# A change to a kernel

A Trainium2 kernel in raw Bass. Each change is traced through the code before it is run; then its result is given, and at the end why.

## The inputs

From the reference program:

~~~python
D_MODEL = 1024
BATCH = 1
SEQ = 128
DEPTH = 2
DEC_BATCH = 1
DEC_SEQ = 256
PAST_LEN = 128
GRID_W = 64
N_ATTN_LAYERS = (DEPTH + 1) // 2
N_FOURIER_LAYERS = DEPTH // 2
HEAD_DIM = 64
ATTN_WIDTH = D_MODEL // 2
N_HEADS = ATTN_WIDTH // HEAD_DIM
N_KV_HEADS = N_HEADS // 4
KV_GROUPS = N_HEADS // N_KV_HEADS
KV_WIDTH = N_KV_HEADS * HEAD_DIM
WINDOW = 128
Q_BLOCK = 128
POOL_WINDOWS = (2, 4, 8, 16)
POOL_GROUPS = len(POOL_WINDOWS)
POOL_WIDTH = D_MODEL // 2
POOL_GROUP_DIM = POOL_WIDTH // POOL_GROUPS
MIX_IN_A = ATTN_WIDTH + 2 * KV_WIDTH + POOL_WIDTH
MIX_OUT_A = ATTN_WIDTH + POOL_WIDTH
FOURIER_GROUPS = 4
FOURIER_WIDTH = D_MODEL
FOURIER_GROUP_DIM = FOURIER_WIDTH // FOURIER_GROUPS
N_EXPERT_GROUPS = 4
EXPERTS_PER_GROUP = 4
N_EXPERTS = N_EXPERT_GROUPS * EXPERTS_PER_GROUP
TOP_K = 2
D_EXPERT = D_MODEL // 2
ROPE_THETA = 10000.0
EPS = 1e-6
NEG = -1e30
kernel_name = "hybrid_dit_window_pool_fourier_hmoe_step"
~~~

The reference program's inputs, by name, type and shape:

~~~text
x_prompt: float32 [1, 128, 1024]
x_sample: float32 [1, 256, 1024]
cache_k: float32 [1, 1, 128, 2, 64]
cache_v: float32 [1, 1, 128, 2, 64]
c: float32 [1, 1024]
c_ctx: float32 [1024]
ada_w: float32 [2, 1024, 6144]
ada_b: float32 [2, 6144]
norm_mix: float32 [2, 1024]
norm_ffn: float32 [2, 1024]
a_w_in: float32 [1, 1024, 1280]
a_q_norm: float32 [1, 64]
a_k_norm: float32 [1, 64]
a_sink: float32 [1, 8]
pool_w: float32 [1, 4, 128, 128]
pool_scale: float32 [1, 512]
a_w_out: float32 [1, 1024, 1024]
f_w_in: float32 [1, 1024, 1024]
f_w_out: float32 [1, 1024, 1024]
router_g_w: float32 [2, 1024, 4]
router_g_b: float32 [2, 4]
router_e_w: float32 [2, 1024, 16]
router_e_b: float32 [2, 16]
moe_w1: float32 [2, 16, 1024, 512]
moe_w3: float32 [2, 16, 1024, 512]
moe_w2: float32 [2, 16, 512, 1024]
~~~

## The kernel

This version passes the check below. Parts that the changes do not touch are left out, as marked.

~~~python
from contextlib import ExitStack
import concourse.bass as bass
from concourse import mybir
import numpy as np
F32 = mybir.dt.float32
F32R = mybir.dt.float32r
BF16 = mybir.dt.bfloat16
I32 = mybir.dt.int32
ALU = mybir.AluOpType
ACT = mybir.ActivationFunctionType
AX = mybir.AxisListType
P = 128
D = 1024
KT = D // P
L = 2
# ... lines 16 to 18 left out
NT = TOK // P
# ... lines 20 to 30 left out
NE = 16
NG = 4
EPG = 4
DE = 512
FC = DE // P
FG = 4
FD = D // FG
HALF = 512
BLK = 64
PAIRS = 2 * TOK
NPAIR = NE // 2
# ... lines 42 to 44 left out
END_PARTS = [(0, HALF), (HALF, HALF + HALF // 2), (HALF + HALF // 2, D)]
# ... lines 46 to 51 left out
NS = 7
SLOT = KT * HALF
# ... lines 54 to 84 left out
    half, nf = HD // 2, HD // 4
# ... lines 86 to 144 left out
class Turns:
# ... lines 146 to 148 left out
        self.last = {}
        self.of = {}
    def fill(self, key, who, bank=None, whole=True):
# ... lines 152 to 154 left out
        before = None
        if bank in self.last:
            _, _, who0, k0, _ = self.of[self.last[bank]]
            assert k0 is not None
            before = (who0, k0)
        self.of[key] = [bank, None, who, None, before]
        self.last[bank] = key
# ... lines 162 to 177 left out
        self.last = {}
def plan():
# ... lines 180 to 195 left out
    def norm(s, *tiles, step=t.add):
        for t_ in tiles:
            for q in range(2):
                step(("norm", s, t_, q), "dve" if q else "act")
    def project(l):
        for hh in range(2):
# ... lines 202 to 289 left out
    def values(i, half, between=None):
# ... lines 291 to 346 left out
def build(nc, x_prompt, x_sample, cache_k, cache_v, ada_w,
# ... lines 348 to 363 left out
    N_WIN = [1, 5, 6]
# ... lines 365 to 377 left out
    with ctx:
# ... lines 379 to 390 left out
        def sem(name):
            return ctx.enter_context(nc.semaphore(name))
        ring = sb("ring", [P, NS, SLOT])
# ... lines 394 to 400 left out
        before_bf, ones_bf = (sb(f"{k}_bf", [P, P], BF16)[:, :] for k in ("before", "ones"))
# ... lines 402 to 461 left out
        aT = zone(FC * 2 * BLK).rearrange("p (k s) -> p k s", k=FC)
# ... lines 463 to 469 left out
        h_low = sb_over("h_low", [P, NT, D], F32R, "h")
        high_in = NT * QUAD
        assert high_in + 2 * D + HIGH_SPLIT <= N_ATT
        h_high = [sb_over(f"h_high{t}", [P, D], F32R, "special", high_in + t * D) for t in range(2)]
        h_high.append(sb_over("h_high2", [P, HIGH_SPLIT], F32R, "special", high_in + 2 * D))
        h_high.append(sb_over("h_high3", [P, D - HIGH_SPLIT], F32R, "Z", high_at))
# ... lines 476 to 480 left out
        def high_pieces(t, hh):
            cuts = [HALF * hh, HALF * (hh + 1)]
            if t == NT - 1 and cuts[0] < HIGH_SPLIT < cuts[1]:
                cuts.insert(1, HIGH_SPLIT)
            return list(zip(cuts[:-1], cuts[1:]))
        assert start["ckT_in"] == start["pool_ws"] + 4 * NPG * P and start["cv"] == start["ckT_in"] + 4 * KVW
        Sel = sb_over("Sel", [P, NT, QUAD], F32R, "pool_ws")
        scratch = special[:, 0:D]
# ... lines 489 to 521 left out
        ys = sb_over("ys", [P, 2, D], F32R, "T")
        Cs = sb_over("Cs", [P, 2, TOK], F32R, "T", 2 * D)
        wg = sb_over("wg", [P, D], F32, "T", D)
# ... lines 525 to 535 left out
        banks = [ctx.enter_context(nc.psum_tensor(f"bank{i}", [P, HALF], F32)) for i in range(8)]
        psA, psH = banks[0:2]
        psX, psD, psK = banks[2:4], banks[4:6], banks[6:8]
        psB = [*psK, *psX, psH, psK[0]]
        psB_end = [*psK, psX[1], psH, psX[0], *psD, *psK]
# ... lines 541 to 546 stand in the diff
        special_in = sem("special_in")
        full = sem("full")
        act_emptied = sem("act_emptied")
        dve_emptied = sem("dve_emptied")
        emptied = {"act": act_emptied, "dve": dve_emptied}
# ... lines 552 to 571 left out
        x_ready = sem("x_ready")
# ... lines 573 to 578 left out
        out_done = sem("out_done")
        kv_out_done = sem("kv_out_done")
        steps = ("sel_ready",
# ... lines 582 to 585 left out
                 "up_full",
# ... lines 587 to 597 left out
                 "back_out")
        pairs = [{k: sem(f"{k}_{l}") for k in steps} for l in range(L)]
        overs = [{k: sem(f"over_{k}_{l}") for k in steps + ("weights", "done")} for l in range(L)]
        block = ctx.enter_context(nc.Block())
        def expert_item(n):
            for l in range(L):
                if 0 <= n - n_exp[l] < 3 * NE:
                    return l, (n - n_exp[l]) // 6, (n - n_exp[l]) % 6
        def late_count(n):
            return 16 * sum(expert_item(i) is not None for i in range(n % NS, n + 1, NS))
        def last_use(n, half=1):
            if expert_item(n):
                l, p, m = expert_item(n)
                if m < 4:
                    return pairs[l]["up_full" if half else "up_half"], 2 * p + m // 2 + 1
                return pairs[l]["down_full"], 2 * p + half + 1 + (p == NPAIR - 1 and half)
            for m in range(len(ADA)):
                if ada_at(m) == n:
                    return full, turn[("ada", m)][1]
            for c, m in enumerate(N_WIN):
                if m == n:
                    return full, turn[("z", c, NT - 1)][1]
            for first, keys in ((N_WOUT, [("out", 0, c, NT - 1) for c in range(2)]),
                                (N_FIN, [("uT", 4 * c + 3) for c in range(2)]),
                                (N_FOUT, [("out", 1, c, NT - 1) for c in range(2)])):
                if first <= n < first + len(keys):
                    return full, turn[keys[n - first]][1]
        def read_turn(n):
            return turn[("gate", n, 1) if ADA[n][1] in GATE_CHUNKS else ("adaT", n)]
        def stage_bank(key, e):
            bank, n, who, k, before = turn[key]
            taken[who] += 1
            assert k == taken[who], "an engine empties its banks in the plan's order"
            e.wait_ge(full, n)
            return banks[bank]
        taken = {"act": 0, "dve": 0}
        loads = {small_in: 0, params_in: 0}
# ... lines 635 to 640 stand in the diff
                if n >= NS:
                    sp.wait_ge(*last_use(n - NS))
                sp.dma_start(ring[:, n % NS, 0:src.shape[1]], src).then_inc(arrived[n % NS], 16)
            def parameters():
                for l in range(L):
                    small_load(sp, router_w[:, l, :, 0:NG], router_g_w[l].rearrange("(k p) n -> p k n", p=P), params_in)
                    small_load(sp, router_w[:, l, :, NG:NG + NE], router_e_w[l].rearrange("(k p) n -> p k n", p=P), params_in)
                    small_load(sp, router_b[0:NG, l:l + 1], router_g_b[l:l + 1, :].rearrange("a n -> n a"), params_in)
                    small_load(sp, router_b[NG:NG + NE, l:l + 1], router_e_b[l:l + 1, :].rearrange("a n -> n a"), params_in)
                small_load(sp, sink_in[:, :], a_sink[0:1, :].to_broadcast([P, NH]), params_in)
                small_load(sp, qk_gain[:, 0, :], a_q_norm[0:1, :].to_broadcast([P, HD]), params_in)
                small_load(sp, qk_gain[:, 1, :], a_k_norm[0:1, :].to_broadcast([P, HD]), params_in)
                small_load(sp, pool_ws[:, :, :], pool_w[0].rearrange("g c d -> c g d"), params_in)
                small_load(sp, ckT_in[:, :], cache_k[0, 0].rearrange("s h d -> s (h d)"), params_in)
                small_load(sp, cv[:, :], cache_v[0, 0].rearrange("s h d -> s (h d)"), params_in)
                sp.dma_start(special[:, 0:N_ATT], att_const).then_inc(special_in, 16)
            small_load(sp, rows[:, :], row_in[0:N_ROWS, :], small_in)
            small_load(sp, brows[:, :], row_in[N_ROWS:N_ROWS + N_BROWS, :], small_in)
            small_load(sp, cst[:, :], const, small_in)
            def z_part(j):
                w = KT * W_IN_COLS[0] // 4
                landed = z_weights[j] if j < 3 else arrived[N_WIN[0]]
                sp.dma_start(ring[:, N_WIN[0], w * j:w * (j + 1)], w_in_items[0][:, w * j:w * (j + 1)]).then_inc(landed, 16)
            sp.dma_start(ring[:, 0, 0:SLOT // 2], before0[0][:, 0:SLOT // 2]).then_inc(ada_first, 16)
            sp.dma_start(ring[:, 0, SLOT // 2:], before0[0][:, SLOT // 2:]).then_inc(arrived[0], 16)
            z_part(0)
            for t in range(1, NT):
                sp.dma_start(x[:, t, :], x_sample[0, (t - 1) * P:t * P, :]).then_inc(x_in[t], 16)
            for j in range(1, 4):
                weights(j + 1, before0[j + 1])
                z_part(j)
            for n, src in enumerate(before0):
                if n > 4:
                    weights(n, src)
                if n == NS - 1:
                    sp.wait_ge(zeroed, 1)
                    parameters()
            for l in range(L):
                n0, s, o = n_exp[l], pairs[l], overs[l]
# ... lines 680 to 691 stand in the diff
                        expert(2 * p + u, 6 * p + k, w)
                sp.wait_ge(plan_ready, l + 1)
                blocks = sp.value_load(plan_i[0:1, NOV:NOV + 1], min_val=0, max_val=NOV)
                with sp.If(blocks > 0):
                    with sp.Fori(0, NOV) as j:
                        with sp.If(j < blocks):
                            sp.wait_ge(s["down_full"], 2 * (NPAIR - 1))
                            sp.wait_ge(o["done"], j + 1)
                            ex = sp.value_load(plan_i[0:1, bass.ds(j, 1)], min_val=0, max_val=NE - 1)
                            for m, w in enumerate((moe_w1, moe_w3, moe_w2)):
                                sp.dma_start(ring[:, m, :], w[l, bass.ds(ex, 1), :, :].rearrange("a p n -> p (a n)"))\
# ... lines 703 to 715 stand in the diff
            gp.memset(router_w[:, :, :, :], 0.0)
            gp.memset(router_b[:, :], 0.0)
            gp.memset(cond[:, :, :], 0.0).then_inc(zeroed, 1)
            gp.wait_ge(kv_out_ready, 1)
# ... lines 720 to 722 left out
        def _(act):
# ... lines 724 to 726 left out
            def rms(s, t):
                if s == 0:
                    act.wait_ge(x_in[t], 16)
                else:
                    act.wait_ge(x_ready, NT * (s - 1) + t + 1)
                act.activation(h[:, t, :], x[:, t, :], ACT.Square, accum_out=stat[:, 0, t:t + 1])
                act.drain()
                act.activation(stat[:, 1, t:t + 1], stat[:, 0, t:t + 1], ACT.Sqrt, scale=1.0 / D, bias=con("eps"))\
# ... lines 735 to 740 left out
            def ada_read(n):
                l, cc = ADA[n]
                if cc in GATE_CHUNKS:
                    s = 2 * l + (cc >= 10)
                    if s > 0:
                        act.wait_ge(x_ready, NT * s)
                    for k in range(2):
                        b = stage_bank(("gate", n, k), act)
                        emptied_inc(act.activation(gate_b[:, k, HALF * (cc % 2):HALF * (cc % 2 + 1)], b[:, :], ACT.Copy))
            def ada(n0, n1):
                for n in range(n0, n1):
                    ada_product(n)
                    if n > n0:
                        ada_read(n - 1)
                ada_read(n1 - 1)
            def affine(s, t):
                l, f = s // 2, s % 2
                act.wait_ge(affine_ready, 4 * (s + 1))
                b = stage_bank(("norm", s, t, 0), act)
# ... lines 760 to 764 left out
            def first_affine(j, t):
                key = ("norm", 0, t, j // 2)
# ... lines 767 to 874 left out
            def moe(l):
                def silu(s, p):
                    act.wait_ge(s["up_full"], 2 * p + 1)
# ... lines 878 to 883 left out
                def hidden_cols(s, p):
                    act.wait_ge(s["mid_full"], p + 1)
                    act.activation(aT, psA[:, :].rearrange("p (k s) -> p k s", k=FC), ACT.Copy).then_inc(s["act_cols"], 1)
# ... lines 887 to 890 left out
                def pair(s, p, b):
                    silu(s, p)
                    comb_copy(s, p, b, 2 * BLK)
                    hidden_cols(s, p)
                s, o = pairs[l], overs[l]
# ... lines 896 to 899 left out
                for p in range(NPAIR - 1):
                    pair(s, p, p % 2)
                    down_high(s, p, 2 * BLK)
                act.wait_ge(plan_ready, l + 1)
                blocks = act.value_load(plan_i[0:1, NOV:NOV + 1], min_val=0, max_val=NOV)
                with act.If(blocks > 0):
                    with act.Fori(0, NOV) as j:
                        with act.If(j < blocks):
                            act.wait_ge(o["up_full"], 2 * j + 1)
                            act.activation(sil, psA[:, :], ACT.Silu).then_inc(o["silu_out"], 1)
                            comb_copy(o, j, 0, BLK)
                            hidden_cols(o, j)
                            down_high(o, j, BLK)
                pair(s, NPAIR - 1, 1)
                down_high(s, NPAIR - 1, 2 * BLK, END_PARTS)
            for l in range(L):
# ... lines 916 to 957 left out
                ada_product(n + 1)
                ada_read(n)
                ada_read(n + 1)
                moe(l)
# ... lines 962 to 967 stand in the diff
                dve.drain()
            def emptied_inc(ins):
                ins.then_inc(dve_emptied, 1)
            def bc(ap, *shape):
                return ap.to_broadcast([P, *shape])
            def norm(s, t):
                dve.wait_ge(rms_ready, NT * s + t + 1)
                dve.reciprocal(stat[:, 0, t:t + 1], stat[:, 1, t:t + 1])
                settle()
                dve.tensor_scalar(h[:, t, :], x[:, t, :], stat[:, 0, t:t + 1], None, ALU.mult).then_inc(normed, 1)
            def affine(s, t):
                l, f = s // 2, s % 2
                b = stage_bank(("norm", s, t, 1), dve)
# ... lines 981 to 986 left out
            def first_affine(j, t):
                key = ("norm", 0, t, j // 2)
# ... lines 989 to 1014 left out
            def ada(n0, n1):
                for n in range(n0, n1):
                    ada_read(n)
            def low_part(l, i):
                for hh in range(2):
                    dve.wait_ge(h_high_out, 2 * NT * l + 2 * i + hh + 1)
                    b = stage_bank(("tokens", l, i, hh), dve)
                    for a, e in high_pieces(i, hh):
                        last = dve.tensor_tensor(h_low[:, i, a:e], b[:, a - HALF * hh:e - HALF * hh], high(i, a, e), ALU.subtract)
                    emptied_inc(last)
            def gated_add(l):
                dve.wait_ge(act_emptied, turn[("gate", MIX_GATE[l] + 1, 1)][3])
                for hh in range(2):
                    for i in range(NT):
                        b = stage_bank(("out", l, hh, i), dve)
                        cs = slice(HALF * hh, HALF * (hh + 1))
                        n = NT * hh + i
                        gated = scratch[:, HALF * (n % 2):HALF * (n % 2 + 1)]
                        emptied_inc(dve.tensor_tensor(gated, b[:, :], gate_b[:, min(i, 1), cs], ALU.mult))
                        settle()
                        last = dve.tensor_tensor(x[:, i, cs], x[:, i, cs], gated, ALU.add)
                        if hh == 1:
                            last.then_inc(x_ready, 1)
# ... lines 1038 to 1162 left out
            def moe(l):
# ... lines 1164 to 1168 left out
                def hidden(s, p):
                    dve.wait_ge(s["silu_out"], p + 1)
                    dve.wait_ge(s["up_full"], 2 * p + 2)
# ... lines 1172 to 1192 left out
                def add_back(s, p, out):
                    for n in range(2 * NT):
                        dve.wait_ge(s["back_full"], p * (2 * NT) + (n + 1))
                        a = x[:, n // 2, HALF * (n % 2):HALF * (n % 2 + 1)]
                        dve.tensor_tensor(a, a, out[n][:, :], ALU.add).then_inc(s["back_out"], 1)
                    settle()
                def last_back(n, i):
                    a, e = END_PARTS[n]
                    j = NT * n + i
                    dve.wait_ge(s["back_full"], (NPAIR - 1) * 2 * NT + j + 1)
                    dve.tensor_tensor(x[:, i, a:e], x[:, i, a:e], psB_end[j][:, 0:e - a], ALU.add)\
                       .then_inc(s["back_out"], 1)
                def end_part(op, n):
                    op(s, NPAIR - 1, 2 * BLK, n, *END_PARTS[n])
                def pair(s, p, b):
                    q, half = p // 2, p % 2
                    if 0 < p < NPAIR - 1:
                        down_parts(s, p - 1, 2 * BLK)
# ... lines 1211 to 1220 left out
                    weights_and_gates(s, p, b, 2 * BLK)
# ... lines 1222 to 1224 left out
                s, o = pairs[l], overs[l]
                dve.sem_inc(o["done"], 1)
                dve.wait_ge(s["gathered"], 4)
                dve.wait_ge(act_emptied, turn[("gate", LAST_GATE[l] + 1, 1)][3])
                for p in range(NPAIR - 1):
                    pair(s, p, p % 2)
                down_parts(s, NPAIR - 2, 2 * BLK)
                dve.wait_ge(plan_ready, l + 1)
                blocks = dve.value_load(plan_i[0:1, NOV:NOV + 1], min_val=0, max_val=NOV)
                with dve.If(blocks > 0):
                    add_back(o, 0, 3 * psK)
                    with dve.Fori(0, NOV) as j:
                        with dve.If(j < blocks):
                            one_hot(o, BLK)
                            settle()
                            weighted(o, BLK)
                            dve.wait_ge(o["gathered"], j + 1)
                            dve.tensor_copy(xT[:, 0, :, 0:BLK], psX[0][:, :].rearrange("p (k s) -> p k s", k=KT))\
                               .then_inc(o["x_cols"], 1)
                            dve.wait_ge(o["silu_out"], j + 1)
                            dve.wait_ge(o["up_full"], 2 * j + 2)
                            dve.tensor_tensor(a_s, sil, psH[:, :], ALU.mult).then_inc(o["prod_out"], 1)
                            weights_and_gates(o, j, 0, BLK)
                            down_parts(o, j, BLK)
                            add_back(o, j + 1, 3 * psK)
                            dve.drain().then_inc(o["done"], 1)
                    dve.memset(Cs[:, 0, :].bitcast(F32), 0.0)
                dve.drain().then_inc(sums_ready, 1)
                pair(s, NPAIR - 1, 1)
# ... lines 1254 to 1260 left out
                end_part(gated_part, 2)
                last_back(0, 2)
                end_part(low_part_of, 2)
                for i in range(NT):
# ... lines 1265 to 1274 stand in the diff
            dve.tensor_copy(ones_bf, con("ones"))
            dve.memset(Ms[:, NT, :], 0.0)
            b = stage_bank("rows", dve)
            dve.wait_ge(zeroed, 1)
            dve.tensor_copy(colv[:, :], b[:, 0:N_ROWS])
            dve.tensor_copy(bcol[:, :], b[:, P:P + N_BROWS])
            for k, r in enumerate((R_CCTX, R_C)):
                last = dve.tensor_copy(cond[:, :, k], b[:, 2 * P + r:2 * P + r + KT])
            emptied_inc(last)
            norm(0, 0)
            ada_read(0)
            first_affine(0, 0)
            norm(0, 1)
            norm(0, 2)
# ... lines 1289 to 1293 left out
            for cc in range(len(W_IN_COLS)):
                for i in range(NT):
                    if turn[("z", cc, i)][2] == "dve":
                        b = stage_bank(("z", cc, i), dve)
                        w, a = W_IN_COLS[cc], sum(W_IN_COLS[:cc])
# ... lines 1299 to 1426 left out
        def _(pe):
            def begin(key):
                bank, n, who, k, before = turn[key]
                if before is not None:
                    pe.wait_ge(emptied[before[0]], before[1])
# ... lines 1432 to 1435 left out
            def item(n, w=HALF):
                pe.wait_ge(arrived[n % NS], 16 * (n // NS + 1))
# ... lines 1438 to 1480 left out
            def norm(s, *tiles):
                for t in tiles:
                    pe.wait_ge(normed, NT * s + t + 1)
                    for q in range(2):
                        b = begin(("norm", s, t, q))
                        for k in range(4):
                            j = 4 * q + k
                            last = pe.transpose(b[:, k * P:(k + 1) * P], h[:, t, j * P:(j + 1) * P], ident)
                        last.then_inc(full, 1)
# ... lines 1490 to 1521 left out
            def route(l):
                pe.wait_ge(params_in, loads[params_in])
                logits = begin(("logits", l))
                for t in range(NT):
# ... lines 1526 to 1528 left out
                    for k in range(KT):
                        q = k % 4
                        cs = slice(t * P, (t + 1) * P)
                        last = pe.matmul(logits[32 * q:32 * q + 32, cs], router_w[:, l, k, :], T[:, k, cs],
                                         start=(k < 4), stop=(k >= 4), skip_group_check=True)
# ... lines 1534 to 1547 left out
                pe.matmul(b[:, 0:(NT + 1) * NE], before_bf, Ms.rearrange("p t e -> p (t e)"),
                          start=True, stop=False, skip_group_check=True)
                for t in range(NT):
                    later = NT - t
                    last = pe.matmul(b[:, (t + 1) * NE:(NT + 1) * NE], ones_bf,
                                     Ms[:, t, :].unsqueeze(1).to_broadcast([P, later, NE]),
                                     start=False, stop=(t == NT - 1), skip_group_check=True)
# ... lines 1555 to 1557 left out
            def moe(l):
                s, o = pairs[l], overs[l]
                n0 = n_exp[l]
                for who, k in of_gather[l]:
                    pe.wait_ge(emptied[who], k)
                def first_gather():
                    for t in range(NT):
                        pe.wait_ge(s["sel_ready"], t + 1)
                        for part in range(2):
                            if (t, part) == (NT - 1, 1):
                                pe.wait_ge(dve_emptied, turn[("tokens", l, NT - 1, 1)][3])
                            for k in range(2):
                                rows_ = (high(t, k * P, (k + 1) * P), h_low[:, t, k * P:(k + 1) * P])[part]
                                last = pe.matmul(psX[0][:, k * QUAD:(k + 1) * QUAD], rows_, Sel[:, t, 0:QUAD],
                                                 start=(t + part + k == 0), stop=(t == NT - 1 and part == 1),
                                                 skip_group_check=True)
                    last.then_inc(s["gathered"], 1)
                def gather(s, out, k0, k1, w):
                    for k in range(k0, k1):
                        for t in range(NT):
                            for part in range(2):
                                rows_ = (high(t, k * P, (k + 1) * P), h_low[:, t, k * P:(k + 1) * P])[part]
                                last = pe.matmul(out[:, (k - k0) * w:(k - k0 + 1) * w], rows_, Sel[:, t, 0:w],
                                                 start=(t == 0 and part == 0), stop=(t == NT - 1 and part == 1))
# ... lines 1582 to 1589 left out
                def up_part(out, b, s0, ws, k0, k1):
                    for k in range(k0, k1):
                        for u, w in enumerate(ws):
                            last = pe.matmul(out[BLK * u:BLK * (u + 1), :], xT[:, b, k, s0 + BLK * u:s0 + BLK * (u + 1)],
                                             w[:, k, :], start=(k == 0), stop=(k == KT - 1), skip_group_check=True)
                    return last
                def middle(s):
                    for k in range(FC):
                        last = pe.transpose(psA[:, k * P:(k + 1) * P], a_s[:, k * P:(k + 1) * P], ident)
                    last.then_inc(s["mid_full"], 1)
                def combine_rows(s, s0, w):
# ... lines 1601 to 1611 stand in the diff
                        last = pe.matmul(bank[:, 0:e - a], Cs[0:w, b, t * P:(t + 1) * P], ys[0:w, part, a:e],
                                         start=(part == 0), stop=(part == 1))
                    last.then_inc(s["back_full"], 1)
                def back(s, n, b, w, bank):
                    hh = n % 2
                    back_columns(s, n // 2, HALF * hh, HALF * (hh + 1), b, w, bank)
                def pair(p):
                    q, half, b = p // 2, p % 2, p % 2
                    first, last, late = p == 0, p == NPAIR - 1, p >= NPAIR - 2
                    added = (p - 1) * (2 * NT)
                    def arrive(k, half):
                        for n in (n0 + 6 * p + k, n0 + 6 * p + k + 1):
                            if half:
# ... lines 1625 to 1636 stand in the diff
                            pe.wait_ge(s["x_cols"], 4)
                            up_part(out, q % 2, s0, weights(k), KT - 2, KT).then_inc(s["up_full"], 1)
                        else:
                            up_part(out, q % 2, s0, weights(k), KT // 2, KT).then_inc(s["up_full"], 1)
                    def backs(n0, n1):
                        for n in range(n0, n1):
# ... lines 1643 to 1647 left out
                            if n == 2 and not late:
# ... lines 1649 to 1651 left out
                            if n == 5:
                                pe.wait_ge(s["back_out"], added + 1)
                            back(s, n, 1 - b, 2 * BLK, psB[n])
# ... lines 1655 to 1658 left out
                    s0 = 2 * BLK * half
# ... lines 1660 to 1662 left out
                    if p >= 2:
                        pe.wait_ge(s["back_out"], added)
                    combine_rows(s, s0, 2 * BLK)
                    if not late:
# ... lines 1667 to 1670 left out
                    if not late and not first:
                        gather_step(4 * (q + 1) + 2 * half + 1)
                    if not first:
                        backs(0, 2)
                    pe.wait_ge(s["prod_out"], p + 1)
                    middle(s)
                    if first:
                        gather_step(4 * (q + 1) + 2 * half + 1)
                    else:
# ... lines 1680 to 1686 stand in the diff
                            j = NT * n + t
                            if j > 6:
                                pe.wait_ge(s["back_out"], (NPAIR - 1) * 2 * NT + j - 6)
                            back_columns(s, t, *END_PARTS[n], 1, 2 * BLK, psB_end[j])
                    arrive(4, 0)
                    for k in range(FC):
                        done = down(k, 0, ws, 0, HALF)
                    done.then_inc(s["down_full"], 1)
                    arrive(4, 1)
                    if not last:
                        for k in range(FC):
                            done = down(k, 1, ws, HALF, D)
                        done.then_inc(s["down_full"], 1)
                        return
                    pe.wait_ge(s["comb_out"], NPAIR)
                    for k in range(FC):
                        done = down(k, 1, ws, *END_PARTS[1])
                    done.then_inc(s["down_full"], 1)
                    pe.wait_ge(s["back_out"], (NPAIR - 1) * 2 * NT)
# ... lines 1706 to 1711 stand in the diff
                    last_backs(2)
                first_gather()
                for n in range(1, 4):
                    gather_step(n)
                pe.wait_ge(act_emptied, marks[l]["act"])
                pe.wait_ge(dve_emptied, marks[l]["dve"])
                for p in range(NPAIR - 1):
# ... lines 1719 to 1721 left out
                with pe.If(blocks > 0):
                    pe.wait_ge(s["comb_out"], NPAIR - 1)
                    pe.wait_ge(s["down_out"], 2 * (NPAIR - 1))
                    pe.wait_ge(s["back_out"], (NPAIR - 2) * 2 * NT)
                    pe.wait_ge(s["act_cols"], NPAIR - 1)
                    for n in range(2 * NT):
                        if n >= 2:
                            pe.wait_ge(o["back_out"], n - 1)
                        back(o, n, 0, 2 * BLK, psK[n % 2])
                    with pe.Fori(0, NOV) as j:
                        with pe.If(j < blocks):
                            pe.wait_ge(o["sel_ready"], j * NT + NT)
# ... lines 1734 to 1740 stand in the diff
                            pe.wait_ge(o["prod_out"], j + 1)
                            middle(o)
                            combine_rows(o, 0, BLK)
# ... lines 1744 to 1750 stand in the diff
                            for n in range(2 * NT):
                                pe.wait_ge(o["back_out"], j * (2 * NT) + (2 * NT + n - 1))
                                back(o, n, 0, BLK, psK[n % 2])
                pair(NPAIR - 1)
            pe.wait_ge(zeros_ready, 1)
            for _ in range(3):
                pe.matmul(banks[7][:, :], zeros[:, 0:P], zeros[:, P:P + HALF], start=True, stop=True)
# ... lines 1758 to 1764 left out
            for _ in range(2):
                pe.matmul(banks[7][:, 0:HALF // 2], zeros[:, 0:P], zeros[:, P:P + HALF // 2], start=True, stop=True)
            def norm_part(i, q):
                pe.wait_ge(normed, i + 1)
                b = begin(("norm", 0, i, q))
# ... lines 1770 to 1772 left out
            def z_part(j, i):
                if j < 3:
                    pe.wait_ge(z_weights[j], 16)
                    w = ring[:, N_WIN[0], :].rearrange("p (k n) -> p k n", k=KT)
                else:
                    w = item(N_WIN[0], W_IN_COLS[0])
# ... lines 1779 to 1787 left out
            def keep_warm(n, w=HALF):
# ... lines 1789 to 1792 left out
            keep_warm(1, HALF // 2)
# ... lines 1794 to 1813 left out
            for cc in range(1, len(W_IN_COLS)):
                wd = W_IN_COLS[cc]
                w = item(N_WIN[cc], wd)
# ... lines 1817 to 1830 left out
            for g in range(NPG):
                b = begin(("pool", g))
                cs = slice(U0 + g * P, U0 + (g + 1) * P)
# ... lines 1834 to 1947 left out
            for g in range(FG):
                done_by(("uT", 2 * g))
                for i in range(NT):
                    b = begin(("v", i, g))
                    sums, differences = (uT[:, 2 * g + n, i * P:(i + 1) * P] for n in range(2))
                    pe.matmul(b[:, 0:FH + 1], sums, four("sums"), start=True, stop=False, skip_group_check=True)
                    pe.matmul(b[:, 1 + FH // 2:1 + FH], differences, four("odd"), start=False, stop=True, skip_group_check=True)
# ... lines 1955 to 1957 left out
            def along_tokens(out, g, a, e, part):
                pe.matmul(out[:, 0:SEQ], v[:, 0, g, a:e], four("time_ctx")[:, part * SEQ:(part + 1) * SEQ],
                          start=True, stop=True, skip_group_check=True)
                for q in range(2):
                    last = pe.matmul(out[:, SEQ:TOK], v[:, 1 + q, g, a:e], tl[:, q, part, :],
                                     start=(q == 0), stop=(q == 1), skip_group_check=True)
# ... lines 1964 to 1974 left out
NAMES = ["x_prompt", "x_sample", "cache_k", "cache_v", "c", "c_ctx", "ada_w", "ada_b", "norm_mix",
         "norm_ffn", "a_w_in", "a_q_norm", "a_k_norm", "a_sink", "pool_w", "pool_scale", "a_w_out",
         "f_w_in", "f_w_out", "router_g_w", "router_g_b", "router_e_w", "router_e_b", "moe_w1",
         "moe_w3", "moe_w2"]
def kernel(**inputs):
# ... lines 1980 to 1985 left out
    heads = arrays["a_w_out"][:, 0:AW].reshape(1, NKV, NH // NKV, HD, D).transpose(0, 2, 1, 3, 4)
    arrays["a_w_out"] = np.concatenate([heads.reshape(1, AW, D), arrays["a_w_out"][:, AW:]], 1)
    arrays["f_w_in"] = np.ascontiguousarray(arrays["f_w_in"][:, :, slot_order(FEATURE_SLOTS)])
    arrays["f_w_out"] = np.ascontiguousarray(arrays["f_w_out"][:, slot_order(FREQ_SLOTS), :])
    def by_partition(w, widths):
        k = w.shape[-2] // P
        out, at = [], 0
        for n in widths:
            b = w[..., at:at + n].reshape(*w.shape[:-2], k, P, n)
            out.append(np.ascontiguousarray(np.swapaxes(b, -3, -2)).reshape(*w.shape[:-2], P, k * n))
            at += n
        return out
    w = arrays["ada_w"].reshape(L, D, 2, 3, KT, P)
    turned = np.stack([w[:, :, :, 0], w[:, :, :, 1]], -2).reshape(L, D, 2, 2 * D)
    arrays["ada_w"] = np.concatenate([turned, w[:, :, :, 2].reshape(L, D, 2, D)], -1).reshape(L, D, 6 * D)
    arrays["ada_w"] = np.stack(by_partition(arrays["ada_w"], [HALF] * ADA_C), 1)
# ... lines 2002 to 2008 stand in the diff
    for name, columns in (("const", constant_columns()), ("att_const", attention_columns()),
                          ("four_const", fourier_columns())):
        arrays[name] = np.concatenate([np.asarray(v, np.float32) for v in columns.values()], 1)
    for name, a in arrays.items():
        args.append(nc.dram_tensor(f"in_{name}", a.shape, F32, kind="ExternalInput").ap())
    outs = {"y_prompt": (1, SEQ, D), "y_sample": (1, DEC, D),
            "new_cache_k": (1, 1, SEQ, NKV, HD), "new_cache_v": (1, 1, SEQ, NKV, HD)}
    for name, shape in outs.items():
        args.append(nc.dram_tensor(name, shape, F32, kind="ExternalOutput").ap())
    build(nc, *args)
    got = run_bass_kernel_spmd(nc, [{f"in_{k}": a for k, a in arrays.items()}], core_ids=[0]).results[0]
    return tuple(got[name] for name in outs)
~~~

## The check

Each version is built for the chip and then run in the instruction-level simulator with its race detector on. The run must end, and the outputs must be finite and agree with the reference within bounds. A version can fail by a data race, a semaphore race, a deadlock, NaN or inf, wrong values, a read of memory that it has not written, or a refusal by the build. The simulator fills memory that was never written with NaN and refuses most reads of bytes that still belong to an earlier tile.

## Change 1, to the kernel above

~~~diff
--- before.py
+++ after.py
@@ -541,6 +541,7 @@
         end_banks = [*psD, psA]
         arrived = [sem(f"arrived{i}") for i in range(NS)]
         arrived_late = [sem(f"arrived_late{i}") for i in range(NS)]
+        arrived_end = [sem(f"arrived_end{i}") for i in range(4)]
         small_in = sem("small_in")
         params_in = sem("params_in")
         x_in = [sem(f"x_in{t}") for t in range(NT)]
@@ -635,6 +636,10 @@
         def small_load(e, dst, src, which):
             loads[which] += 16
             e.dma_start(dst, src).then_inc(which, 16)
+        def store_tokens(e, i, a, b, backs):
+            e.wait_ge(pairs[L - 1]["back_out"], (NPAIR - 1) * 2 * NT + backs)
+            dst = y_prompt[0] if i == 0 else y_sample[0, (i - 1) * P:i * P, :]
+            e.dma_start(dst[:, a:b], x[:, i, a:b]).then_inc(out_done, 16)
         @block.sync
         def _(sp):
             def weights(n, src):
@@ -680,12 +685,15 @@
                 if l == 1:
                     for n, src in enumerate(before1):
                         weights(N_MIX1 + n, src)
+                def expert_words(e, k, w, half, a, b, landed=None):
+                    n = n0 + k
+                    sp.wait_ge(*last_use(n - NS, half))
+                    if landed is None:
+                        landed = (arrived, arrived_late)[half][n % NS]
+                    sp.dma_start(ring[:, n % NS, a:b], w[l, e, :, a:b]).then_inc(landed, 16)
                 def expert(e, k, w):
-                    n = n0 + k
-                    for half, landed in enumerate((arrived, arrived_late)):
-                        sp.wait_ge(*last_use(n - NS, half))
-                        cs = slice(SLOT // 2 * half, SLOT // 2 * (half + 1))
-                        sp.dma_start(ring[:, n % NS, cs], w[l, e, :, cs]).then_inc(landed[n % NS], 16)
+                    for half in range(2):
+                        expert_words(e, k, w, half, SLOT // 2 * half, SLOT // 2 * (half + 1))
                 items = [(0, moe_w1), (1, moe_w1), (0, moe_w3), (1, moe_w3), (0, moe_w2), (1, moe_w2)]
                 for p in range(NPAIR - 1):
                     for k, (u, w) in enumerate(items):
@@ -703,13 +711,20 @@
                                   .then_inc(o["weights"], 16)
                 sp.wait_ge(o["done"], blocks + 1)
                 p = NPAIR - 1
-                for k, (u, w) in enumerate(items):
-                    expert(2 * p + u, 6 * p + k, w)
+                cuts = [0, SLOT // 2, 3 * SLOT // 4, SLOT]
+                for half in range(2):
+                    for u in range(2):
+                        expert_words(2 * p + u, 6 * p + u, moe_w1, half, SLOT // 2 * half, SLOT // 2 * (half + 1))
+                for m in (2, 4):
+                    for c in range(3):
+                        for u in range(2):
+                            expert_words(2 * p + u, 6 * p + m + u, items[m][1], min(c, 1), cuts[c], cuts[c + 1],
+                                         arrived_end[m - 2 + u] if c == 2 else None)
             for i in range(NT):
-                sp.wait_ge(x_ready, 3 * NT + i + 1)
-                dst = y_prompt[0] if i == 0 else y_sample[0, (i - 1) * P:i * P, :]
-                sp.dma_start(dst, x[:, i, :]).then_inc(out_done, 16)
-            sp.wait_ge(out_done, 16 * NT)
+                store_tokens(sp, i, 0, HALF, i + 1)
+            for i in (0, 2):
+                store_tokens(sp, i, HALF, D, 2 * NT + i + 1)
+            sp.wait_ge(out_done, 16 * 2 * NT)
             sp.wait_ge(kv_out_done, 32)
         @block.gpsimd
         def _(gp):
@@ -962,6 +977,7 @@
                 if l == 0:
                     act.wait_ge(sums_ready, 1)
                     act.dma_start(special[:, 0:N_FOUR], four_const).then_inc(special_in, 16)
+            store_tokens(act, 1, HALF, D, 2 * NT + 2)
         @block.vector
         def _(dve):
             def settle():
@@ -1265,10 +1281,11 @@
                     last_back(1, i)
                 for i in range(NT):
                     last_back(2, i)
-                    settle()
-                    dve.sem_inc(x_ready, 1)
-                    if l == 0 and i > 0:
-                        norm(2, i - 1)
+                    if l == 0:
+                        settle()
+                        dve.sem_inc(x_ready, 1)
+                        if i > 0:
+                            norm(2, i - 1)
             dve.memset(zeros, 0.0).then_inc(zeros_ready, 1)
             dve.wait_ge(small_in, loads[small_in])
             dve.tensor_copy(before_bf, con("before"))
@@ -1601,11 +1618,17 @@
                     for t in range(NT):
                         last = pe.transpose(psK[0][0:w, t * P:(t + 1) * P], CT[:, t, s0:s0 + w], ident)
                     last.then_inc(s["comb_full"], 1)
+                def down_columns(w2, k, a, e):
+                    if (a, e) == (HALF, D):
+                        return w2[:, FC * a:FC * e].rearrange("p (c k n) -> p c k n", c=2, k=FC)[:, :, k, :]
+                    return w2[:, FC * a:FC * e].rearrange("p (k n) -> p k n", k=FC)[:, k, :]
                 def down(k, n, ws, a, e):
-                    hh = a // HALF
                     for u, w2 in enumerate(ws):
-                        last = pe.matmul(end_banks[n][BLK * u:BLK * (u + 1), 0:e - a], aT[:, k, BLK * u:BLK * (u + 1)],
-                                         w2[:, FC * hh + k, a - HALF * hh:e - HALF * hh], start=(k == 0), stop=(k == FC - 1), skip_group_check=True)
+                        out = end_banks[n][BLK * u:BLK * (u + 1), 0:e - a]
+                        if (a, e) == (HALF, D):
+                            out = out.rearrange("p (c n) -> p c n", c=2)
+                        last = pe.matmul(out, aT[:, k, BLK * u:BLK * (u + 1)],
+                                         down_columns(w2, k, a, e), start=(k == 0), stop=(k == FC - 1), skip_group_check=True)
                     return last
                 def back_columns(s, t, a, e, b, w, bank):
                     for part in range(2):
@@ -1625,12 +1648,22 @@
                                 pe.wait_ge(arrived_late[n % NS], late_count(n))
                             else:
                                 pe.wait_ge(arrived[n % NS], 16 * (n // NS + 1))
+                    def arrive_end(k):
+                        for u in range(2):
+                            pe.wait_ge(arrived_end[k - 2 + u], 16 * (l + 1))
+                    def slots(k):
+                        return [ring[:, n % NS, :] for n in (n0 + 6 * p + k, n0 + 6 * p + k + 1)]
                     def weights(k):
-                        return [ring[:, n % NS, :].rearrange("p (k n) -> p k n", k=KT)
-                                for n in (n0 + 6 * p + k, n0 + 6 * p + k + 1)]
+                        return [w.rearrange("p (k n) -> p k n", k=KT) for w in slots(k)]
                     def up(out, k):
                         arrive(k, 0)
                         up_part(out, q % 2, s0, weights(k), 0, KT // 2).then_inc(s["up_half"], 1)
+                        if last and k == 2:
+                            arrive(k, 1)
+                            up_part(out, q % 2, s0, weights(k), KT // 2, KT - 2)
+                            arrive_end(k)
+                            up_part(out, q % 2, s0, weights(k), KT - 2, KT).then_inc(s["up_full"], 1)
+                            return
                         arrive(k, 1)
                         if first and k == 0:
                             up_part(out, q % 2, s0, weights(k), KT // 2, KT - 2)
@@ -1680,7 +1713,7 @@
                         backs(2, 2 * NT)
                         pe.wait_ge(s["gated_out"], 2 * p)
                     pe.wait_ge(s["act_cols"], p + 1)
-                    ws = weights(4)
+                    ws = slots(4)
                     def last_backs(n):
                         pe.wait_ge(s["down_out"], 2 * p + n + 1)
                         for t in range(NT):
@@ -1706,6 +1739,8 @@
                     for k in range(FC):
                         if k == FC // 2:
                             last_backs(0)
+                        if k == 0:
+                            arrive_end(4)
                         done = down(k, 2, ws, *END_PARTS[2])
                     done.then_inc(s["down_full"], 1)
                     last_backs(1)
@@ -1734,7 +1769,7 @@
                             gather(o, psX[0], 0, KT, BLK)
                             pe.wait_ge(o["x_cols"], j + 1)
                             pe.wait_ge(o["weights"], j * 48 + 48)
-                            ow = [ring[:, m, :].rearrange("p (k n) -> p k n", k=KT) for m in range(3)]
+                            ow = [ring[:, m, :].rearrange("p (k n) -> p k n", k=KT) for m in range(2)]
                             up_part(psA, 0, 0, ow[0:1], 0, KT).then_inc(o["up_full"], 1)
                             up_part(psH, 0, 0, ow[1:2], 0, KT).then_inc(o["up_full"], 1)
                             pe.wait_ge(o["weighted"], j + 1)
@@ -1744,7 +1779,7 @@
                             pe.wait_ge(o["act_cols"], j + 1)
                             for hh in range(2):
                                 for k in range(FC):
-                                    done = down(k, hh, ow[2:], HALF * hh, HALF * (hh + 1))
+                                    done = down(k, hh, [ring[:, 2, :]], HALF * hh, HALF * (hh + 1))
                                 done.then_inc(o["down_full"], 1)
                             pe.wait_ge(o["comb_out"], j + 1)
                             pe.wait_ge(o["down_out"], 2 * j + 2)
@@ -2002,7 +2037,7 @@
     arrays["a_w_in"] = np.concatenate(by_partition(arrays["a_w_in"][0], W_IN_COLS), 1)
     for name in ("a_w_out", "f_w_in", "f_w_out"):
         arrays[name] = np.stack(by_partition(arrays[name][0], [HALF, HALF]))
-    for name, widths in (("moe_w1", [DE]), ("moe_w3", [DE]), ("moe_w2", [HALF, HALF])):
+    for name, widths in (("moe_w1", [DE]), ("moe_w3", [DE]), ("moe_w2", [e - a for a, e in END_PARTS])):
         arrays[name] = np.concatenate(by_partition(arrays[name], widths), -1)
     arrays["rows"] = np.concatenate([arrays.pop(name).reshape(-1, P) for name in
                                      ("norm_mix", "norm_ffn", "c_ctx", "c", "pool_scale", "ada_b")])
~~~

### Trace

1. The hunks in order.
 - Four new semaphores `arrived_end[0..3]`.
 - `store_tokens`: waits on `pairs[L-1]["back_out"]`, then stores a column range of `x` and increments `out_done`.
 - SP `expert_words` takes over the body of `expert`.
 - The SP loads of the last pair are reordered. Items m = 2 and 4 come in three pieces, the third on `arrived_end`.
 - The final stores are split into halves, and `out_done` is awaited at `16 * 2 * NT`.
 - ACT issues one store after its layer loop.
 - DVE drops the last layer's drain and `x_ready` increment.
 - PE `down` reads w2 through `down_columns`; `end_banks` are unchanged.
 - PE `arrive_end`, `slots`, and a split `up` for k = 2 of the last pair. `ws` becomes flat slots.
 - `arrive_end(4)` before the third down part.
 - The overflow path takes two `ow` views and flat `ring[:, 2, :]`.
 - Host packing of `moe_w2` with widths 512, 256, 256.

2. Host layout against `down_columns`. `by_partition` emits, for each width n, a run of k*n columns. Here k = 512/128 = 4 = FC. The runs are 4*512 = 2048, 4*256 = 1024 and 1024, so they start at 0, 2048 and 3072. The total is 4096 = SLOT.
 - `(0, HALF)`: `w2[:, 0:2048]` as (k=4, n=512). It matches run 0.
 - `(512, 768)`: `w2[:, 2048:3072]` as (4, 256). It matches run 1.
 - `(768, 1024)`: `w2[:, 3072:4096]` as (4, 256). It matches run 2.
 - `(HALF, D)`: `w2[:, 2048:4096]` as (c=2, k=4, n=256), then `[:, :, k, :]`. Element (c, n) is model column 512 + 256c + n of row block k.

 The output is viewed as `p (c n)`, so bank column 256c + n receives that element. The moving operand is 2*256 = 512 elements and the output is one bank of 512 fp32. The Trainium skill allows 512 moving columns and one bank per matmul. Both innermost runs are contiguous, partitions come from dim 0, and the output starts at partition 0 or 64. Legal and correct.

3. All callers of `down`. The ordinary pair uses (0, HALF) and (HALF, D). The last pair uses `END_PARTS[1]` and `END_PARTS[2]` after (0, HALF). Overflow uses HALF * hh to HALF * (hh + 1), that is the same two ranges as an ordinary pair. Each passes flat slots: `slots(4)` or `[ring[:, 2, :]]`. The overflow DMA still loads all of w2 into slot 2 and PE waits `j * 48 + 48`. The reduced `ow` has entries 0 and 1, and only `ow[0:1]` and `ow[1:2]` are used. No caller keeps the old `FC * hh + k` view.

4. Pieces of the last pair. `cuts = [0, 2048, 3072, 4096]`. For w3 (m = 2) each k is 512 columns: piece 0 is k 0..3, piece 1 is k 4..5, piece 2 is k 6..7. PE reads k 0..3 after `arrive(2, 0)`, k 4..5 after `arrive(2, 1)`, and `KT - 2` = 6..7 after `arrive_end(2)`. For w2 the pieces equal runs 0, 1 and 2. `down(k, 0, ...)` follows `arrive(4, 0)`, part 1 follows `arrive(4, 1)`, and part 2 begins at k == 0 with `arrive_end(4)`. Every read is covered.
 Semaphore indices: SP uses `m - 2 + u`, giving 0, 1 for m = 2 and 2, 3 for m = 4. PE uses `k - 2 + u`, the same. Each gets 16 per layer, and PE waits 16 and then 32. Each in-flight load has its own semaphore, as the Trainium skill asks for DMA completions.

5. Do the old counts still hold? Piece 0 increments `arrived` once and piece 1 increments `arrived_late` once per item. Piece 2 touches neither. `late_count` counts one 16 per expert item, so it is unchanged. Items 0 and 1 (w1) get both halves in the two-level loop. Counts close.

6. Overwriting a slot. Item 42+k reuses the slot of item 35+k. For k = 0 this is p 5, m 5: `down_full` 11 for half 0, 12 for half 1. For k = 1 it is p 6, m 0: `up_half` or `up_full` 13. For k = 5 it is p 6, m 4: `down_full` 13 for half 0, 14 for half 1. The old down part 0 reads columns 0:2048 and part 1 reads 2048:4096, also in the new packing, so half granularity remains true. Piece c = 2 uses `min(c, 1)` = 1, hence the late wait. The later reuse of w2 slots waits 2*7 + 1 + 1 + 1 = 17, incremented after part 2. For w3, p 7 waits `up_full` 16, which the new branch increments once after k 7. `up_half` is also incremented once before the branch.

7. Can the new order deadlock? Every `last_use` wait of SP up to the last pair's loads is met by pair 6 or earlier, and pair 6 needs none of these loads. PE consumes w1, w3, w2 in the order SP issues them. The overflow gate `o["done"], blocks + 1` still stands ahead. In `up`, `last` is the boolean of `pair`, and `up` itself assigns no `last`. No cycle.

8. Is layer 1's increment of `arrived_end` ordered after layer 0's wait? Its SP wait needs pair 6 of layer 1 on PE, far after PE passed the wait for 16 in layer 0. Ordered.

9. Final stores. `back_out` reaches (NPAIR - 1) * 2 * NT = 42 from ordinary pairs, with NT = 3. Then `last_back` adds one for each j = NT * n + i. The store of columns 0:512 waits 42 + i + 1, that is j = i. The store of 512:1024 waits 42 + 6 + i + 1, that is j = 6 + i, which includes j = 3 + i. ACT's store of i = 1 waits 42 + 8, matching. The printed tail runs `last_back(0, 2)`, then all n = 1, then all n = 2. The calls for (0, 0) and (0, 1) are left out; the count of PE's `j - 6` waits relies on the same order.

10. Does dropping the drain expose the write? Each `last_back` carries its own `then_inc`, and the Trainium skill says engine-attached updates fire on completion. The threshold needs every one of those increments, so both column parts have finished. Earlier ordinary-pair adds to `x` in the last layer also increment `back_out`; overflow adds end in `dve.drain()` and precede pair 7. A store of 0:512 beside a DVE write of 512:768 touches separate bytes.

11. Who still needs `x_ready` at 3*NT + i + 1? `rms(s, t)` waits NT * (s - 1) + t + 1, at most 9 for s = 3. `ada_read` waits NT * s, also at most 9 with l = 1. Increments reach 9 without the last layer's increments after `last_back`. The printed waits close.

12. `out_done`: three half stores plus two on SP and one on ACT are six, giving 96 = 16 * 2 * 3. A full total cannot be met by a subset, so queues finishing in any order do no harm. `store_tokens(act, ...)` stands after the layer loop, and its wait depends only on PE and DVE work already fed by ACT. The four additional semaphores are few, although the full tally is partly left out.

13. Weighing: no fault followed from any step. The riskiest new access is the third w2 piece, columns 3072:4096, closed by `arrive_end(4)` before `down(k, 2, ws, *END_PARTS[2])` with the matching host widths. The next is the undrained store of `x`, closed by the per-instruction increment of `back_out`. The forecast is a pass.

Verdict before the run: it passes the check (chance of passing: 90 in 100).

### Result

The version passed the check. It also gave the right result on a Trainium2 chip.

## Why change 1 passed

A near version failed with a semaphore race:

~~~text
SemaphoreRace: PE (I-5114) waits for semaphore $113 arrived_late6 >= 112, which can be met by SP (I-394) (incremented it to 112) and also by SP (I-398) (incremented it to 128): on hardware the wait may pass after either.
~~~

From that version to this one:

~~~diff
--- before.py
+++ after.py
@@ -542,4 +542,5 @@
         arrived = [sem(f"arrived{i}") for i in range(NS)]
         arrived_late = [sem(f"arrived_late{i}") for i in range(NS)]
+        arrived_end = [sem(f"arrived_end{i}") for i in range(4)]
         small_in = sem("small_in")
         params_in = sem("params_in")
@@ -604,10 +605,6 @@
                 if 0 <= n - n_exp[l] < 3 * NE:
                     return l, (n - n_exp[l]) // 6, (n - n_exp[l]) % 6
-        def late_parts(n):
-            item = expert_item(n)
-            return 0 if item is None else 2 if item[1] == NPAIR - 1 and item[2] >= 2 else 1
-        def late_count(n, part=None):
-            before = sum(late_parts(i) for i in range(n % NS, n, NS))
-            return 16 * (before + (late_parts(n) if part is None else part))
+        def late_count(n):
+            return 16 * sum(expert_item(i) is not None for i in range(n % NS, n + 1, NS))
         def last_use(n, half=1):
             if expert_item(n):
@@ -689,8 +686,9 @@
                     for n, src in enumerate(before1):
                         weights(N_MIX1 + n, src)
-                def expert_words(e, k, w, half, a, b):
+                def expert_words(e, k, w, half, a, b, landed=None):
                     n = n0 + k
                     sp.wait_ge(*last_use(n - NS, half))
-                    landed = (arrived, arrived_late)[half][n % NS]
+                    if landed is None:
+                        landed = (arrived, arrived_late)[half][n % NS]
                     sp.dma_start(ring[:, n % NS, a:b], w[l, e, :, a:b]).then_inc(landed, 16)
                 def expert(e, k, w):
@@ -714,13 +712,13 @@
                 sp.wait_ge(o["done"], blocks + 1)
                 p = NPAIR - 1
-                for m in (0, 2, 4):
-                    late = late_parts(n0 + 6 * p + m)
-                    cuts = [(0, 0, SLOT // 2)]
-                    for part in range(late):
-                        n = SLOT // 2 // late
-                        cuts.append((1, SLOT // 2 + n * part, SLOT // 2 + n * (part + 1)))
-                    for half, a, b in cuts:
+                cuts = [0, SLOT // 2, 3 * SLOT // 4, SLOT]
+                for half in range(2):
+                    for u in range(2):
+                        expert_words(2 * p + u, 6 * p + u, moe_w1, half, SLOT // 2 * half, SLOT // 2 * (half + 1))
+                for m in (2, 4):
+                    for c in range(3):
                         for u in range(2):
-                            expert_words(2 * p + u, 6 * p + m + u, items[m][1], half, a, b)
+                            expert_words(2 * p + u, 6 * p + m + u, items[m][1], min(c, 1), cuts[c], cuts[c + 1],
+                                         arrived_end[m - 2 + u] if c == 2 else None)
             for i in range(NT):
                 store_tokens(sp, i, 0, HALF, i + 1)
@@ -1645,10 +1643,13 @@
                     first, last, late = p == 0, p == NPAIR - 1, p >= NPAIR - 2
                     added = (p - 1) * (2 * NT)
-                    def arrive(k, half, part=None):
+                    def arrive(k, half):
                         for n in (n0 + 6 * p + k, n0 + 6 * p + k + 1):
                             if half:
-                                pe.wait_ge(arrived_late[n % NS], late_count(n, part))
+                                pe.wait_ge(arrived_late[n % NS], late_count(n))
                             else:
                                 pe.wait_ge(arrived[n % NS], 16 * (n // NS + 1))
+                    def arrive_end(k):
+                        for u in range(2):
+                            pe.wait_ge(arrived_end[k - 2 + u], 16 * (l + 1))
                     def slots(k):
                         return [ring[:, n % NS, :] for n in (n0 + 6 * p + k, n0 + 6 * p + k + 1)]
@@ -1659,7 +1660,7 @@
                         up_part(out, q % 2, s0, weights(k), 0, KT // 2).then_inc(s["up_half"], 1)
                         if last and k == 2:
-                            arrive(k, 1, 1)
+                            arrive(k, 1)
                             up_part(out, q % 2, s0, weights(k), KT // 2, KT - 2)
-                            arrive(k, 1)
+                            arrive_end(k)
                             up_part(out, q % 2, s0, weights(k), KT - 2, KT).then_inc(s["up_full"], 1)
                             return
@@ -1725,5 +1726,5 @@
                         done = down(k, 0, ws, 0, HALF)
                     done.then_inc(s["down_full"], 1)
-                    arrive(4, 1, 1 if last else None)
+                    arrive(4, 1)
                     if not last:
                         for k in range(FC):
@@ -1740,5 +1741,5 @@
                             last_backs(0)
                         if k == 0:
-                            arrive(4, 1)
+                            arrive_end(4)
                         done = down(k, 2, ws, *END_PARTS[2])
                     done.then_inc(s["down_full"], 1)
~~~

The fragile place is the late half of the last pair's w3 and w2 items, loaded as two DMAs and awaited in two stages. SP issues both without waiting for the first to land. In the near version both incremented `arrived_late[n % NS]`, and PE waited first for `late_count(n, 1)`, then for 16 more. The message shows it: PE's wait for `arrived_late6 >= 112` can be met by SP I-394 (to 112) and by SP I-398 (to 128). Those are likely the two late pieces of one item in slot 6; the message does not name the item.

The deciding rule is on the DMA skill page: with two DMAs in flight on one semaphore, the later one's engine completions can fill the earlier one's count, so loads in flight together that are awaited separately need separate semaphores. The message agrees.

Here `arrived_end[m - 2 + u] if c == 2 else None` moves the last piece to another semaphore. The middle piece alone adds 16 to `arrived_late`, which keeps `late_count(n)` at one 16 per expert item. PE calls `arrive(k, 1)` before rows `KT // 2` to `KT - 2`, and `arrive_end(k)` before the rest. For w2, `arrive_end(4)` precedes the third down part. The four semaphores rise by 16 per layer, matching `16 * (l + 1)`.

The trace in hindsight. Step 4 decided it: pieces of 2048, 1024 and 1024 columns, each on its own semaphore, with PE waits 16 and 32 on `arrived_end`. Step 5 adds that `arrived` and `arrived_late` still rise once per item. Recounting step 6 gives 11 and 12, 13, 14, then 17 and 16, as written; steps 9, 11 and 12 recount to 42, 9 and 96. Step 9 rests on left-out calls of `last_back(0, 0)` and `last_back(0, 1)`, and step 12 on a semaphore total that is not fully printed. The pass in the simulator and the right result on the chip settle both for this kernel. Step 4 reached the rule but did not single it out as the riskiest point; step 13 named the third w2 piece, which the same wait protects.

To carry over. When one load is split into DMAs that are in flight together and consumed in stages, check that each piece awaited separately increments its own semaphore, and that the older cumulative counts still get one increment per item.
